# A change to a kernel

A Trainium2 kernel in Tile. Each change is traced through the code before it is run; then its result is given, and at the end why.

## The inputs

From the reference program:

~~~python
D_MODEL = 1024
BATCH = 1
SEQ = 512
DEPTH = 1
D_MIX = 2 * D_MODEL
D_ML = D_MIX // 2
N_ML_HEADS = 4
ML_HEAD_DIM = D_ML // N_ML_HEADS
QK_CONV = 4
ML_CHUNK = 128
D_CV = D_MIX - D_ML
CV_KERNEL = 31
N_IN = 2 * D_ML + D_ML + D_ML + 2 * N_ML_HEADS + 2 * D_CV
D_FF = ((8 * D_MODEL // 3 + 127) // 128) * 128
FFN_KERNEL = 3
N_MOD = 6
EPS = 1e-6
kernel_name = "hymba_style_mlstm_conformer_convffn_block"
_drawn_inputs = setup_inputs
def setup_inputs(seed: int = 0) -> dict:
    key = jax.random.key(seed)
    ks = jax.random.split(key, 24)
    def nrm(k, shape, scale):
        return jax.random.normal(k, shape, jnp.float32) * scale
    def gain(k, shape):
        return 1.0 + nrm(k, shape, 0.05)
    Ly = DEPTH
    fbias = jnp.linspace(3.0, 6.0, N_ML_HEADS, dtype=jnp.float32)[None, :] + nrm(ks[9], (Ly, N_ML_HEADS), 0.1)
    return {
        "x": nrm(ks[0], (BATCH, SEQ, D_MODEL), 1.0),
        "c": nrm(ks[1], (BATCH, D_MODEL), 1.0),
        "ada_w": nrm(ks[2], (Ly, D_MODEL, N_MOD * D_MODEL), 0.5 * D_MODEL ** -0.5),
        "ada_b": nrm(ks[3], (Ly, N_MOD * D_MODEL), 0.02),
        "mix_pre_g": gain(ks[4], (Ly, D_MODEL)),
        "mix_post_g": gain(ks[5], (Ly, D_MODEL)),
        "w_in": nrm(ks[6], (Ly, D_MODEL, N_IN), D_MODEL ** -0.5),
        "qk_conv_w": nrm(ks[7], (Ly, QK_CONV, 2 * D_ML), QK_CONV ** -0.5),
        "qk_conv_b": nrm(ks[8], (Ly, 2 * D_ML), 0.02),
        "igate_b": nrm(ks[10], (Ly, N_ML_HEADS), 0.1),
        "fgate_b": fbias,
        "ml_norm_g": gain(ks[11], (Ly, D_ML)),
        "cv_dw_w": nrm(ks[12], (Ly, CV_KERNEL, D_CV), CV_KERNEL ** -0.5),
        "cv_dw_b": nrm(ks[13], (Ly, D_CV), 0.02),
        "cv_ln_g": gain(ks[14], (Ly, D_CV)),
        "cv_ln_b": nrm(ks[15], (Ly, D_CV), 0.02),
        "w_out": nrm(ks[16], (Ly, D_MIX, D_MODEL), D_MIX ** -0.5),
        "ffn_pre_g": gain(ks[17], (Ly, D_MODEL)),
        "ffn_post_g": gain(ks[18], (Ly, D_MODEL)),
        "ffn_up": nrm(ks[19], (Ly, D_MODEL, 2 * D_FF), D_MODEL ** -0.5),
        "ffn_conv_w": nrm(ks[20], (Ly, FFN_KERNEL, 2 * D_FF), FFN_KERNEL ** -0.5),
        "ffn_conv_b": nrm(ks[21], (Ly, 2 * D_FF), 0.02),
        "ffn_down": nrm(ks[22], (Ly, D_FF, D_MODEL), D_FF ** -0.5),
    }
def setup_inputs(seed=0):
    import zlib
    import numpy as np
    out = dict(_drawn_inputs(seed))
    spreads = {}
    factors = {'mix_pre_g': 3.764,
     'mix_post_g': 3.507,
     'qk_conv_b': 64.0,
     'igate_b': 200.0,
     'ml_norm_g': 5.96,
     'cv_dw_b': 6.54,
     'cv_ln_g': 4.35,
     'cv_ln_b': 22.314,
     'ffn_pre_g': 3.004,
     'ffn_post_g': 3.99,
     'ffn_conv_b': 7.391}
    for name, (base, spread) in spreads.items():
        noise = np.random.default_rng([zlib.crc32(name.encode()), seed]).standard_normal(out[name].shape)
        drawn = base * np.exp(spread * noise) if base else spread * noise
        out[name] = __import__('jax').numpy.asarray(drawn.astype(out[name].dtype))
    for name, factor in factors.items():
        out[name] = (out[name] * factor).astype(out[name].dtype)
    return out
~~~

## The kernel

This version passes the check below. Parts that the changes do not touch are left out, as marked.

~~~python
from contextlib import ExitStack, contextmanager
import numpy as np
import concourse.bass as bass
import concourse.tile as tile
from concourse import mybir
from concourse._compat import with_exitstack
from concourse.masks import make_identity
F32 = mybir.dt.float32
F32R = mybir.dt.float32r
BF16 = mybir.dt.bfloat16
AF = mybir.ActivationFunctionType
ALU = mybir.AluOpType
PSUM = bass.MemoryType.PSUM
P = 128
D = 1024
T = 512
KT = D // P
NT = T // P
H = 4
# ... lines 20 to 23 left out
LATER = 100000
# ... lines 25 to 30 left out
RAWS = 2
# ... lines 32 to 44 left out
def decoder_layer(ctx, tc, w_glu0, x, xT, c, adaT, vecs, w_glu, w_qko, w_v0, w_v, w_out, w_os, w_up, w_down, out):
    nc = tc.nc
    V, S, G, PE = nc.vector, nc.scalar, nc.gpsimd, nc.tensor
    const = ctx.enter_context(tc.tile_pool(name="const", bufs=1))
    slots = ctx.enter_context(tc.tile_pool(name="slots", bufs=SLOTS))
    wpool = ctx.enter_context(tc.tile_pool(name="wpool", bufs=WSLOTS))
    raws = ctx.enter_context(tc.tile_pool(name="raws", bufs=RAWS))
    upool = ctx.enter_context(tc.tile_pool(name="upool", bufs=1))
    dram = ctx.enter_context(tc.tile_pool(name="dram", bufs=1, space=bass.MemoryType.DRAM))
    adas = ctx.enter_context(tc.tile_pool(name="adas", bufs=ADAS))
    vpool = ctx.enter_context(tc.tile_pool(name="vpool", bufs=2))
    cvs = ctx.enter_context(tc.tile_pool(name="cvs", bufs=CVS))
# ... lines 57 to 59 left out
    def in_order():
        traced = nc.cur_bb.bb.instructions
        first = traced[-1]
        yield
        a = next(i for i in reversed(range(len(traced))) if traced[i] is first) + 1
        last = {}
        for ins in traced[a:]:
            if ins.engine in (V.engine, S.engine, G.engine):
                if ins.engine in last:
                    tc.add_manual_dep(ins, last[ins.engine].name, mybir.DependencyInfo(mybir.DependencyClass.NoSync, mybir.DependencyReason.DATA),
                                      reason="program order")
                last[ins.engine] = ins
    def slot(name, dt=F32):
        return slots.tile([P, T], dt, tag="t", name=name)
    def mmbank(name):
        return psum.tile([P, T], F32, tag="mm", bufs=4, name=name)
    def atbank(name):
        return psum.tile([P, T], F32, tag="at", bufs=2, name=name)
    cspool = tc.tile_pool(name="cspool", bufs=1, space=PSUM)
    cps = cspool.__enter__().tile([P, D], F32, name="cps")
    cvpool = []
    def cvbank(name):
        return cvpool[0].tile([P, T], F32, tag="cv", name=name)
# ... lines 83 to 96 left out
    cb = const.tile([P, D], F32, name="cb")
# ... lines 98 to 100 left out
    xn = [[slot(f"xn{tt}_{hf}") for hf in range(2)] for tt in range(NT)]
    for tt in range(NT):
        for hf in range(2):
            (nc.scalar if hf else nc.sync).dma_start(xn[tt][hf], x[tt * P : (tt + 1) * P, hf * T : (hf + 1) * T])
    FIRST = VEC["mix_pre_g"][1]
    def vcol(name, i):
        a = VEC[name][0] + i
        return vec[:, a : a + 1]
    def vcols(name, i, n):
        a = VEC[name][0] + i
        return vec[:, a : a + n]
    for hf in range(2):
        PE.matmul(cps[:, hf * T : (hf + 1) * T], ones[:1, :], crow[hf][:1, :], start=True, stop=True)
    first_silu = const.tile([P, 1], F32, name="first_silu")
# ... lines 115 to 130 stand in the diff
                          reason="order on VectorE")
    def ada_done(a, b):
        V.tensor_tensor(out=mod[:, a:b], in0=mod[:, a:b], in1=vcols("ada_b", a, b - a), op=ALU.add)
    def w_split(src, name, pool=None, tag="w", eng=None, pin=None):
        n = src.shape[1]
        pool = pool or wpool
        hi = pool.tile([P, T], F32R, tag=tag, name=f"{name}h")
        lo = pool.tile([P, T], F32R, tag=tag, name=f"{name}l")
        S.activation(hi[:, :n], src, AF.Copy)
        op = (eng or G).tensor_tensor(out=lo[:, :n], in0=src, in1=hi[:, :n].bitcast(F32), op=ALU.subtract)
        if pin is not None:
            behind(op, pin)
        return hi, lo
    def w_load(view, name, pool=None, tag="w"):
        n = view.shape[1]
        r = raws.tile([P, 2048], F32, tag="raw", name=name)
        nc.sync.dma_start(r[:, :n], view)
        return [w_split(r[:, a : min(a + T, n)], f"{name}_{a}", pool, tag) for a in range(0, n, T)]
# ... lines 149 to 152 left out
    def mm3(ps, a, b, start, stop, onto=False):
        for n, (x, y) in enumerate(((a[0], b[0]), (a[0], b[1]), (a[1], b[0]))):
            PE.matmul(ps, x, y, start=start and n == 0, stop=stop and n == 2, skip_group_check=onto)
    def colsum(acc, n, name):
        ps = atbank(name)
# ... lines 158 to 160 left out
    def bcast(col, n, name, bank=atbank):
        ps = bank(name)
# ... lines 163 to 165 left out
    def rms_bcast(ps, n, scale, name, bank=atbank):
        m = n // P
        t = small.tile([P, NT], F32, tag="rt", name=f"{name}_t")
        V.tensor_scalar(out=t[:, :m], in0=ps[:, :m], scalar1=scale, scalar2=EPS, op0=ALU.mult, op1=ALU.add)
        r = small.tile([P, NT], F32, tag="rr", name=f"{name}_r")
        G.tensor_tensor(out=r[:, :m], in0=t[:, :m], in1=mhalf[:, :m], op=ALU.pow)
        return bcast(r, n, f"{name}_b", bank)
    def rms_factor(acc, n, scale, name):
        return rms_bcast(colsum(acc, n, f"{name}_s"), n, scale, name)
    RD = float(D) ** 0.5
    first = []
    def first_load(k):
        r = raws.tile([P, 2048], F32, tag="raw", name=f"ada{k}")
        for i in range(2):
            nc.sync.dma_start(r[:, i * D : (i + 1) * D], adaT[k][:, i * D : (i + 1) * D])
        first.append(r)
    first_load(0)
    nc.scalar.dma_start(vec[:, :FIRST], vecs[:, :FIRST])
    opening = in_order()
    opening.__enter__()
    xjunks = [slot(f"xjunk{hf}") for hf in range(2)]
    TURNED = KT // 2
    def x_turn(tt, xs):
        dg = slot(f"dg{tt}")[:, :P]
        V.tensor_scalar(out=dg, in0=ident, scalar1=xs[:, 1:], scalar2=None, op0=ALU.mult)
# ... lines 191 to 193 left out
    xT_ps = [mmbank(f"xT{j}") for j in range(TURNED)]
    rb_ps = atbank("rb")
    last = None
    for tt in range(NT):
        xsq = small.tile([P, 2], F32, tag="adap", name=f"xsq{tt}")
        S.activation(xjunks[0], xn[tt][0], AF.Square, accum_out=xsq[:, :1])
        V.scalar_tensor_tensor(out=xjunks[1], in0=xn[tt][1], scalar=1.0, in1=xn[tt][1], op0=ALU.mult, op1=ALU.mult, accum_out=xsq[:, 1:])
        if tt == 1:
            S.activation(cb, cps, AF.Silu)
            cspool.__exit__(None, None, None)
            cvpool.append(ctx.enter_context(tc.tile_pool(name="cvpool", bufs=2, space=PSUM)))
# ... lines 205 to 207 left out
        V.tensor_scalar(out=last[:, :1], in0=xsq[:, :1], scalar1=xsq[:, 1:], scalar2=D * EPS, op0=ALU.add, op1=ALU.add)
        G.tensor_tensor(out=last[:, 1:], in0=last[:, :1], in1=mhalf[:, :1], op=ALU.pow)
    x_turn(NT - 1, last)
    rb = slot("rb_s")
    S.activation(rb, rb_ps, AF.Copy)
    part = {}
    def ada_sum(k, i):
        if i == 0:
            part[k] = small.tile([P, 2], F32, tag="adap", name=f"adap{k}")
        junk = small.tile([P, D], BF16, tag="junk", bufs=1, name=f"junk{k}_{i}")
        V.scalar_tensor_tensor(out=junk, in0=first[k][:, i * D : (i + 1) * D], scalar=1.0, in1=cb, op0=ALU.mult, op1=ALU.mult,
# ... lines 219 to 222 left out
    V.tensor_scalar(out=bp1, in0=vcols("ada_b", 0, 2 * KT).rearrange("p (j two) -> p j two", two=2)[:, :, 0], scalar1=1.0, scalar2=None,
                    op0=ALU.add)
    g32 = const.tile([P, KT], F32, name="g32")
    V.tensor_scalar(out=g32, in0=vcols("mix_pre_g", 0, KT), scalar1=RD, scalar2=None, op0=ALU.mult)
    xr = [slot(f"xr{j}") for j in range(KT)]
    def x_out(j, eng):
        if eng is S:
            S.activation(xr[j], xT_ps[j], AF.Copy)
# ... lines 231 to 236 left out
    _, _, u = u_tiles("u")
    def make_u(j, src, n, gs, sh, rb, hi, lo, name):
        t = slots.tile([P, T], F32, tag="t", name=f"{name}t")[:, :n]
        V.scalar_tensor_tensor(out=t, in0=src, scalar=gs, in1=rb, op0=ALU.mult, op1=ALU.mult)
        S.activation(hi, t, AF.Identity, bias=sh)
        V.scalar_tensor_tensor(out=lo, in0=t, scalar=sh, in1=hi.bitcast(F32), op0=ALU.add, op1=ALU.subtract)
# ... lines 243 to 247 left out
    banks0 = [mmbank(f"glu{i}") if i < 4 else atbank(f"glu{i}") if i < 6 else cvbank(f"glu{i}") for i in range(G0)]
    def passes(wk, k, which):
        for a, b in ((0, 0), (1, 0), (0, 1)):
            for i in which:
                PE.matmul(banks0[i], blk(wk, i)[a], u[k][b], start=k == 0 and a == b, stop=False)
    for k in range(KT):
        wk = {}
        r = adas.tile([P, D], F32, tag="ada", name=f"wglu0_{k}")
# ... lines 256 to 265 left out
        V.tensor_scalar(out=gs, in0=part[k][:, :1], scalar1=bp1[:, k : k + 1], scalar2=g32[:, k : k + 1], op0=ALU.add, op1=ALU.mult)
        V.tensor_scalar(out=sh, in0=part[k][:, 1:], scalar1=vcol("ada_b", 2 * k + 1), scalar2=None, op0=ALU.add)
        hi, lo = u[k]
        if k == 0:
            wk[1] = w_split(r[:, T:], "wglu0_0_1", eng=V)
            S.activation(hi, xT_ps[0], AF.Identity, scale=gs, bias=sh)
            V.tensor_scalar(out=xr[0], in0=xT_ps[0], scalar1=gs, scalar2=sh, op0=ALU.mult, op1=ALU.add)
            V.tensor_tensor(out=lo, in0=xr[0], in1=hi.bitcast(F32), op=ALU.subtract)
            wk[0] = w_split(r[:, :T], "wglu0_0_0", eng=V)
# ... lines 275 to 281 left out
        if k >= TURNED:
            V.scalar_tensor_tensor(out=xr[k], in0=xr[k], scalar=gs, in1=rb, op0=ALU.mult, op1=ALU.mult)
        for b in range(2):
            wk[b] = w_split(r[:, b * T : (b + 1) * T], f"wglu0_{k}_{b}", eng=V)
# ... lines 286 to 292 left out
        if k < TURNED:
            V.tensor_tensor(out=lo, in0=xr[k], in1=hi.bitcast(F32), op=ALU.subtract)
        else:
            last_u = V.scalar_tensor_tensor(out=lo, in0=xr[k], scalar=sh, in1=hi.bitcast(F32), op0=ALU.add, op1=ALU.subtract)
# ... lines 297 to 304 left out
    for i, ps in enumerate(banks0):
        glu_ps[i // 2, i % 2] = ps
    def behind(op, other):
        tc.add_manual_dep(op.ins, other.ins.name, mybir.DependencyInfo(mybir.DependencyClass.NoSync, mybir.DependencyReason.DATA),
                          reason="order on VectorE")
# ... lines 310 to 312 left out
        S.activation(t, glu_ps[i, 1], AF.Tanh, scale=0.5)
        V.scalar_tensor_tensor(out=t, in0=t, scalar=1.0, in1=glu_ps[i, 0], op0=ALU.add, op1=ALU.mult)
# ... lines 315 to 328 left out
    behind(V.tensor_scalar(out=cvw, in0=vcols("cv_dw_w", 0, CK * KT), scalar1=0.5, scalar2=None, op0=ALU.mult), last_u)
# ... lines 330 to 333 left out
    def make_v(h):
# ... lines 335 to 337 left out
            r = raws.tile([P, 2048], F32, tag="raw", name=f"wv{h}_{q}")
# ... lines 339 to 346 left out
        va = vpool.tile([P, 2 * T + 8], dt, tag="vh", name=f"v{h}").rearrange("p (c n) -> p c n", c=NT)
# ... lines 348 to 353 left out
        banks = [mmbank(f"v{h}_{tt}") for tt in range(NT)]
        for tt, ps in enumerate(banks):
# ... lines 356 to 365 left out
    def pair(z, hi, lo, pin=None):
        S.activation(hi, z, AF.Copy)
        last_pair[0] = V.tensor_tensor(out=lo, in0=z, in1=hi.bitcast(F32), op=ALU.subtract)
        if pin is not None:
            behind(last_pair[0], pin)
        return hi, lo
    last_pair = [None]
    def conv4(ps, i, name):
        t = slot(f"{name}c")
        w = lambda tap: vcol("qk_conv_w", tap * 16 + i)
        S.activation(t, ps, AF.Identity, bias=vcol("qk_conv_b", i), scale=w(3))
        for d in range(1, 4):
            last_conv4[0] = V.scalar_tensor_tensor(out=t[:, d:], in0=ps[:, : T - d], scalar=w(3 - d), in1=t[:, d:], op0=ALU.mult, op1=ALU.add)
# ... lines 379 to 381 left out
    behind(V.tensor_scalar(out=ghalf, in0=vcols("ml_norm_g", 0, KT), scalar1=0.5, scalar2=None, op0=ALU.mult), last_u)
# ... lines 383 to 385 left out
    taps, acts = {}, {}
# ... lines 387 to 392 left out
    def head_proj(h, i):
        pieces, qs, ks, so = heads[h]
        ps = mmbank(f"qko{h}_{i}")
        proj(ps, pieces, i * KT)
        e = 2 * h + i % 2
        if i < 2:
            qs.append(conv4(ps, e, f"q{h}_{i}"))
        elif i < 4:
            ks.append(conv4(ps, 8 + e, f"k{h}_{i}"))
        else:
            t = slot(f"so{h}_{i}")
            last_act[0] = S.activation(t, ps, AF.Tanh, scale=0.5)
            so.append(t)
        taps[h, i], acts[h, i] = last_conv4[0], last_act[0]
        if (h, i) in CV_BEHIND:
            cv_block(CV_BEHIND[h, i], last_conv4[0])
    last_lo, last_hn = [None], [None]
    def attention(h):
        _, qs, ks, so = heads[h]
# ... lines 412 to 414 left out
        for cc in range(NT):
            n = NS[cc]
            sp = atbank(f"s{h}_{cc}")
# ... lines 418 to 422 left out
            V.scalar_tensor_tensor(out=E[h][cc], in0=sp[:, :n], scalar=DH**-0.5, in1=E[h][cc], op0=ALU.mult, op1=ALU.mult)
            if two:
                E[h][cc] = pair(E[h][cc], *halves_e[cc])
# ... lines 426 to 429 left out
        hn = [slot(f"hn{h}_{i}") for i in range(2)]
        for tt in range(NT):
            o = atbank(f"o{h}_{tt}")
            for cc in range(tt + 1):
                a = (tt - cc) * P
                if two:
                    (eh, el), (vh, vl) = [z[:, a : a + P] for z in E[h][cc]], vs[h][cc]
                    PE.matmul(o[:, : DH + 2], eh, vh, start=cc == 0, stop=False)
                    PE.matmul(o[:, :DH], eh, vl, start=False, stop=False)
                    PE.matmul(o[:, : DH + 2], el, vh, start=False, stop=cc == tt)
# ... lines 440 to 444 left out
            S.activation(hv, o[:, :DH], AF.Copy)
# ... lines 446 to 449 left out
        V.tensor_tensor(out=dm, in0=dm, in1=em[:, :, h], op=ALU.max)
        G.tensor_tensor(out=dm, in0=dm, in1=dm, op=ALU.mult)
        G.tensor_tensor(out=ssq, in0=ssq, in1=dm, op=ALU.add)
        G.tensor_tensor(out=fac, in0=ssq, in1=mhalf, op=ALU.pow)
        for tt in range(NT):
            hv = hn[tt // 2][:, (tt % 2) * DH : (tt % 2 + 1) * DH]
            last_hn[0] = V.tensor_scalar(out=hv, in0=hv, scalar1=fac[:, tt : tt + 1], scalar2=None, op0=ALU.mult)
        yield
        for e in range(2):
            tp = atbank(f"hT{h}_{e}")
# ... lines 460 to 463 left out
            V.scalar_tensor_tensor(out=t, in0=t, scalar=1.0, in1=tp, op0=ALU.add, op1=ALU.mult)
            hi, lo = slot(f"hh{h}_{e}", F32R), slot(f"hl{h}_{e}", F32R)
            g = ghalf[:, 2 * h + e : 2 * h + e + 1]
            S.activation(hi, t, AF.Copy, scale=g)
            last_lo[0] = V.scalar_tensor_tensor(out=lo, in0=t, scalar=g, in1=hi.bitcast(F32), op0=ALU.mult, op1=ALU.subtract)
            hy[2 * h + e] = (hi, lo)
    for _ in make_v(0):
        pass
    def g16(name):
        return const.tile([P, NT, H], F32, name=name)
    fpre = gz[:, :, H : 2 * H]
    fa, fe, fu, fl, fr, lf = (g16(f"g_{i}") for i in ("fa", "fe", "fu", "fl", "fr", "lf"))
    S.activation(fa, fpre, AF.Abs)
    S.activation(fe, fa, AF.Exp, scale=-1.0)
    V.tensor_scalar(out=fu, in0=fe, scalar1=1.0, scalar2=None, op0=ALU.add)
    S.activation(fl, fu, AF.Ln)
    V.reciprocal(fr, fu)
    V.scalar_tensor_tensor(out=fa, in0=fu, scalar=-1.0, in1=fe, op0=ALU.add, op1=ALU.subtract)
    V.tensor_tensor(out=fr, in0=fr, in1=fa, op=ALU.mult)
    V.tensor_tensor(out=fl, in0=fl, in1=fr, op=ALU.subtract)
    V.scalar_tensor_tensor(out=lf, in0=fpre, scalar=0.0, in1=fl, op0=ALU.min, op1=ALU.subtract)
# ... lines 485 to 490 left out
    E = [None] * H
# ... lines 492 to 494 left out
    rowsel = const.tile([P, H], F32R, name="rowsel")
    V.tensor_tensor(out=rowsel, in0=ident[:, :H], in1=ident[:, LOW : LOW + H], op=ALU.add)
    def make_E(h):
        mb = atbank(f"Mb{h}")
        PE.matmul(mb, rowsel[:, h : h + 1].to_broadcast([P, P]), Ms, start=True, stop=True)
        md = slot(f"Md{h}")
        V.tensor_tensor(out=md.rearrange("p (t m) -> p t m", t=NT), in0=mb.rearrange("p (t m) -> p t m", t=NT),
                        in1=cmask[:, None, :].to_broadcast([P, NT, P]), op=ALU.add)
# ... lines 503 to 512 left out
    fps = atbank("fcum")
    fv = fps[:, : NT * H].rearrange("p (t h) -> p t h", t=NT)
    for d in range(NT):
        PE.matmul(fps[:, d * H : NT * H], ones if d else tri, lf[:, : NT - d, :].rearrange("p t h -> p (t h)"), start=d == 0, stop=d == NT - 1)
    Fc, ga = g16("Fc"), g16("ga")
    V.tensor_copy(Fc, fv)
    V.tensor_tensor(out=ga, in0=gz[:, :, :H], in1=Fc, op=ALU.subtract)
    head_proj(0, 3)
    aps = atbank("aT")
    for tt in range(NT):
        PE.matmul(aps[:H, tt * P : (tt + 1) * P], ga[:, tt, :], ident, start=True, stop=True)
    Mr = slot("Mr")[:H, :]
    V.tensor_tensor_scan(out=Mr, data0=aps[:H, :], data1=zero[:H, :].to_broadcast([H, T]), initial=0.0, op0=ALU.max, op1=ALU.max)
    S.activation(Ms[:H, :], Mr, AF.Copy)
    V.tensor_tensor(out=Ms[LOW : LOW + H, :], in0=Mr, in1=Ms[:H, :].bitcast(F32), op=ALU.subtract)
    head_proj(0, 4)
    mps = atbank("mtok")
    mv = mps[:, : NT * H].rearrange("p (t h) -> p t h", t=NT)
    for tt in range(NT):
        PE.matmul(mv[:, tt, :], Mr[:, tt * P : (tt + 1) * P], ident[:H, :H], start=True, stop=True)
    em = g16("em")
    V.tensor_tensor(out=em, in0=Fc, in1=mv, op=ALU.add)
    S.activation(em, em, AF.Exp, scale=-1.0)
    V.tensor_scalar(out=em, in0=em, scalar1=EPS**0.5, scalar2=None, op0=ALU.mult)
    head_proj(0, 5)
    make_E(0)
# ... lines 539 to 549 stand in the diff
        rows = make(name) if make is not cvtile else [make(f"{name}r{hf}") for hf in range(2)]
        for hf, r in enumerate(rows):
            queue.dma_start(r, rows_d[i][hf * T : (hf + 1) * T].partition_broadcast(P))
        return rows
    def gain(i, first, g):
        V.scalar_tensor_tensor(out=gains[:, i * KT : (i + 1) * KT], in0=mod[:, first : first + KT], scalar=RD, in1=vcols(g, 0, KT),
                               op0=ALU.mult, op1=ALU.mult)
    x1_d = [[dram.tile([P, T], F32, tag=f"x1d{tt}_{hf}", name=f"x1d{tt}_{hf}") for hf in range(2)] for tt in range(NT)]
    def cvtile(name):
        return cvs.tile([P, T], F32, tag="cvs", name=name)
    def sq_sum(src, col, name):
        junk = small.tile([P, T], BF16, tag="junk", bufs=1, name=f"{name}junk")
        S.activation(junk, src, AF.Square, accum_out=col)
    def token_factor(sq, name):
        t = small.tile([P, 1], F32, tag="tt", name=f"{name}t")
        V.tensor_scalar(out=t, in0=sq[:, :1], scalar1=sq[:, 1:2], scalar2=D * EPS, op0=ALU.add, op1=ALU.add)
        r = small.tile([P, 1], F32, tag="tr", name=f"{name}r")
        G.tensor_tensor(out=r, in0=t, in1=mhalf[:, :1], op=ALU.pow)
        return r
    def tok(tt):
        return slice(tt * P, (tt + 1) * P)
    HT = T // 2
    KF = 12
    KA = 4
    sc2 = mod[:, 24:40].rearrange("p (j two) -> p j two", two=2)
    msq = const.tile([P, 2 * NT], F32, name="msq")
    def wo_rows(hf, a, b):
# ... lines 577 to 616 stand in the diff
            mm3(ps[q], tf[m][which][q], wf[which, m], m == 0 and which in ("p1", "p5"), m == 1, True)
    ys = [None] * KT
    ysum = const.tile([P, T], F32, name="ysum")
    ysq = const.tile([P, T], F32, name="ysq")
    last_tap = [None]
    def cv_block(j, behind=None):
        tc.cur_priority += LATER
        cp = cvbank(f"cv{j}")
        w = lambda tap: cvw[:, tap * KT + j : tap * KT + j + 1]
        S.activation(cp, cvx[j], AF.Identity, bias=vcol("cv_dw_b", j), scale=w(CK - 1))
        side = None
        for d in range(1, SIDE + 1):
            t = cvs.tile([P, T], F32, tag="cvs", name=f"cs{j}_{d}")
            if d == 1:
                V.memset(t[:, :d], 0.0)
            S.activation(t[:, d:], cvx[j][:, : T - d], AF.Copy, scale=w(CK - 1 - d))
# ... lines 633 to 636 left out
        for d in range(SIDE + 1, CK):
            last_tap[0] = V.scalar_tensor_tensor(out=cp[:, d:], in0=cvx[j][:, : T - d], scalar=w(CK - 1 - d), in1=cp[:, d:], op0=ALU.mult, op1=ALU.add)
            if behind is not None:
                tc.add_manual_dep(last_tap[0].ins, behind.ins.name, mybir.DependencyInfo(mybir.DependencyClass.NoSync, mybir.DependencyReason.DATA),
                                  reason="order on VectorE")
                behind = None
        y = cvx[j]
        S.activation(y, cp, AF.Copy)
        if side is not None:
            G.tensor_tensor(out=y, in0=y, in1=side, op=ALU.add)
        ys[j] = y
        if j:
            mean_of = ys[0] if j == 1 else ysum
            dl = cvtile(f"ydl{j}")
            V.scalar_tensor_tensor(out=dl, in0=mean_of, scalar=-1.0 / j, in1=y, op0=ALU.mult, op1=ALU.add)
# ... lines 652 to 656 left out
        tc.cur_priority -= LATER
    for j in range(5):
        cv_block(j, head0_tap if j == 4 else None)
    def norm_mean():
        tot = cvbank("ytot")
        PE.matmul(tot, ones, ysum, start=True, stop=True)
        dm = cvtile("ydm")
        V.scalar_tensor_tensor(out=dm, in0=tot, scalar=-1.0 / P, in1=ysum, op0=ALU.mult, op1=ALU.add)
        S.activation(dm, dm, AF.Square, scale=KT**-0.5)
        V.tensor_tensor(out=ysq, in0=ysq, in1=dm, op=ALU.add)
        for j in range(KT):
            V.scalar_tensor_tensor(out=ys[j], in0=tot, scalar=-1.0 / D, in1=ys[j], op0=ALU.mult, op1=ALU.add)
    yr = []
    def norm_sums():
        yr.append(colsum(ysq, T, "ry_s"))
    def norm_rows():
        yb = rms_bcast(yr[0], T, 1.0 / D, "ry", cvbank)
        for j in range(KT):
            V.tensor_tensor(out=ys[j], in0=ys[j], in1=yb, op=ALU.mult)
            S.activation(ys[j], ys[j], AF.Silu, bias=vcol("cv_ln_b", j), scale=vcol("cv_ln_g", j))
            if j >= KT // 2:
                continue
            hi, lo = slot(f"yh{j}", F32R), slot(f"yl{j}", F32R)
            S.activation(hi, ys[j], AF.Copy)
            V.tensor_tensor(out=lo, in0=ys[j], in1=hi.bitcast(F32), op=ALU.subtract)
            hy[KT + j] = (hi, lo)
    for h in range(H - 1):
        head_load(h + 1)
        steps = attention(h)
        if h == 0:
            head_proj(1, 0)
        next(steps)
        head_proj(h + 1, 1 if h == 0 else 0)
        next(steps)
        if h:
            head_proj(h + 1, 1)
        head_proj(h + 1, 2)
        next(steps)
        head_proj(h + 1, 3)
        next(steps)
        head_proj(h + 1, 4)
        next(steps)
        if h + 1 in SPLIT:
            for zs in heads[h + 1][1:3]:
                zs[:] = [pair(z, slot(f"qkh{h}", F32R), slot(f"qkl{h}", F32R)) for z in zs]
        head_proj(h + 1, 5)
# ... lines 703 to 708 stand in the diff
            pass
# ... lines 710 to 722 stand in the diff
    next(steps)
    mix_first(0)
    wraw = upool.tile([P, 2, 2048], F32, tag="uh", name="wo_raw")
# ... lines 726 to 795 stand in the diff
    V.scalar_tensor_tensor(out=gains[:, KT : 2 * KT], in0=sc2[:, :, 0], scalar=1.0, in1=vcols("ffn_pre_g", 0, KT), op0=ALU.add, op1=ALU.mult)
    V.tensor_scalar(out=gains[:, KT : 2 * KT], in0=gains[:, KT : 2 * KT], scalar1=RD, scalar2=None, op0=ALU.mult)
    V.tensor_copy(gains[:, 2 * KT : 3 * KT], sc2[:, :, 1])
    wo = [w for a in range(KA, KF, 4) for w in wo_rows(1, a, a + 4)]
    x1 = [[slot(f"x1_{tt}_{hf}") for hf in range(2)] for tt in range(NT)]
    for tt in range(NT):
        for hf in range(2):
            nc.sync.dma_start(x1[tt][hf], x[tok(tt), hf * T : (hf + 1) * T])
    u2h = upool.tile([P, 2, KT, HT], F32R, tag="uh", name="u2h")
    u2l = upool.tile([P, 2, KT, HT], F32R, tag="ul", name="u2l")
    uns = {}
    def chain_sums(tt):
        ps = banks[tt]
        sq_sum(ps, msq[:, 2 * tt + 1 : 2 * tt + 2], f"mixb{tt}")
        un = adas.tile([P, D], F32, tag="ada", name=f"un{tt}")
        uns[tt] = [un[:, :T], un[:, T:]]
        V.tensor_tensor(out=uns[tt][1], in0=ps, in1=g1r[1], op=ALU.mult)
        return token_factor(msq[:, 2 * tt : 2 * tt + 2], f"rm{tt}")
    def chain_x(tt, r):
        xsq = small.tile([P, 2], F32, tag="xsq", name=f"xsq{tt}")
        for hf, m in enumerate((mg[tt], uns[tt][1])):
            V.scalar_tensor_tensor(out=x1[tt][hf], in0=m, scalar=r, in1=x1[tt][hf], op0=ALU.mult, op1=ALU.add)
            sq_sum(x1[tt][hf], xsq[:, hf : hf + 1], f"x1_{tt}_{hf}")
        for hf, un in enumerate(uns[tt]):
            V.tensor_tensor(out=un, in0=x1[tt][hf], in1=gs2r[hf], op=ALU.mult)
        return token_factor(xsq, f"rf{tt}")
    def chain_u(tt, r):
        for hf, un in enumerate(uns[tt]):
            V.scalar_tensor_tensor(out=un, in0=un, scalar=r, in1=sh2r[hf], op0=ALU.mult, op1=ALU.add)
    turned = {}
    def turn_tile(tt):
        turned[tt] = [atbank(f"xT{tt}_{hf}") for hf in range(2)]
# ... lines 828 to 830 left out
    def turn_out(tt):
        for hf, tp in enumerate(turned[tt]):
# ... lines 833 to 835 left out
            S.activation(hi, part, AF.Copy)
            last_lo[0] = V.tensor_tensor(out=lo, in0=part, in1=hi.bitcast(F32), op=ALU.subtract)
    def mix_last(tt, a, b):
        for n_, k in enumerate(MIX[KA:KF]):
            if a <= n_ < b:
                mm3(banks[tt], (hy[k][0][:, tok(tt)], hy[k][1][:, tok(tt)]), wo[n_], False, n_ == KF - KA - 1, True)
    def raw_up(i):
        r = raws.tile([P, 2048], F32, tag="raw", name=f"wup{i}")
# ... lines 844 to 846 left out
    def up_split(i, r, pool, tag):
        q = len(up_w[i])
        up_w[i].append(w_split(r[:, q * T : (q + 1) * T], f"wup{i}_{q * T}", pool, tag, V))
    NE = 3
    early = []
    def up_half(th, i, only=None):
        for half, ps in enumerate(early[i]):
            if only not in (None, half):
                continue
            for k in range(KT):
                mm3(ps[:, th * HT : (th + 1) * HT], blk(up_w[i], half * KT + k), (u2h[:, th, k, :], u2l[:, th, k, :]), k == 0, k == KT - 1)
    up_w = {0: w_load(w_up[0], "wup0", slots, "t")}
    raw1 = raw_up(1)
    send_rows(KT, 2 * KT, nc.sync)
    gs2r = row(1, cvtile, "gs2", nc.sync)
    sh2r = row(2, cvtile, "sh2", nc.sync)
    raw2 = raw_up(2)
    early += [[mmbank(f"up{i}_{half}") for half in range(2)] for i in range(2)]
    with in_order():
        for tt in range(3):
            mix_last(tt, 0, KF - KA)
# ... lines 868 to 880 left out
        mix_last(3, 7, KF - KA)
# ... lines 882 to 895 left out
        early.append([cvbank(f"up2_{half}") for half in range(2)])
# ... lines 897 to 904 left out
    for tt in range(NT):
# ... lines 906 to 909 left out
    def conv3(ps, i, name):
        t = cvtile(f"{name}c")
        w = lambda tap: vcol("ffn_conv_w", tap * 44 + i)
        S.activation(t, ps, AF.Identity, bias=vcol("ffn_conv_b", i), scale=w(2))
        for d in range(1, 3):
            V.scalar_tensor_tensor(out=t[:, d:], in0=ps[:, : T - d], scalar=w(2 - d), in1=t[:, d:], op0=ALU.mult, op1=ALU.add)
        return t
    NM = NF // 2
    g2_d = [dram.tile([P, 3 * HT], F32, tag=f"g2d{m}", name=f"g2d{m}") for m in range(NM)]
    t2_d = [dram.tile([P, T], F32, tag=f"t2d{m}", name=f"t2d{m}") for m in range(NM)]
    pairs = []
    turn, held = [], [False]
# ... lines 922 to 925 left out
    def split(src, hi, lo):
        S.activation(hi, src, AF.Copy)
        behind_turn(V.tensor_tensor(out=lo, in0=src, in1=hi.bitcast(F32), op=ALU.subtract))
    def forms(m, F):
        a11, a21, a12, a22 = (F[:, b * HT : (b + 1) * HT] for b in range(4))
        s1, s2 = ysum[:, :HT], ysum[:, HT:]
        s4 = ysq[:, (m % 2) * HT : (m % 2 + 1) * HT]
        V.tensor_tensor(out=s1, in0=a21, in1=a22, op=ALU.add)
        V.tensor_tensor(out=a21, in0=a11, in1=a21, op=ALU.subtract)
        V.tensor_tensor(out=s2, in0=s1, in1=a11, op=ALU.subtract)
        V.tensor_tensor(out=s4, in0=a12, in1=s2, op=ALU.subtract)
        own = []
        for n, z in enumerate((F[:, :T], ysum)):
            hi, lo = slot(f"fh{m}_{n}", F32R), slot(f"fl{m}_{n}", F32R)
            split(z, hi, lo)
            own.append((hi, lo))
        pairs.append(own)
        nc.scalar.dma_start(g2_d[m][:, :T], F[:, T : 2 * T])
        nc.scalar.dma_start(g2_d[m][:, T:], s4)
    for i in range(NF):
        if i < NE:
            pa, pg = early[i]
        else:
            pieces = w_load(w_up[i], f"wup{i}")
            if i in (4, 8, 12, 16):
                ada_block(38 + i // 2, last_lo[0])
                ada_block(39 + i // 2, last_lo[0])
            if i == 19:
                ada_done(40, 48)
                gain(3, 40, "ffn_post_g")
                send_rows(3 * KT, KT)
                wide = adas.tile([P, D], F32, tag="ada", name="g2r")
                g2r = row(3, lambda n: [wide[:, :T], wide[:, T:]], "g2")
# ... lines 959 to 969 left out
            F = vpool.tile([P, 2 * T + 8], F32, tag="vh", name=f"F{i // 2}")
        V.tensor_tensor(out=F[:, (i % 2) * T : (i % 2 + 1) * T], in0=a, in1=g, op=ALU.mult)
# ... lines 972 to 976 left out
    p1 = [atbank(f"p1_{q}") for q in range(2)]
    p5 = [cvbank(f"p5_{q}") for q in range(2)]
    p6 = [mmbank(f"p6_{q}") for q in range(2)]
    p7 = [mmbank(f"p7_{q}") for q in range(2)]
    more = upool.tile([P, 2, 2048], F32, tag="uh", name="wdmore")
    kept = upool.tile([P, 5, 3 * HT], F32, tag="ul", name="g2kept")
    def wd_raw(m, n):
        return raws.tile([P, 2048], F32, tag="raw", name=f"wd{n}_{m}") if m % 4 < 2 else more[:, m % 2, :]
# ... lines 985 to 997 left out
    def forms1(m):
        r = loaded.pop(m)
        t3, b11, b12, b22 = (quarter(r, b) for b in range(4))
        V.tensor_tensor(out=t3, in0=b22, in1=b12, op=ALU.subtract)
        V.tensor_tensor(out=b12, in0=b12, in1=b11, op=ALU.subtract)
        V.tensor_tensor(out=b22, in0=b22, in1=b12, op=ALU.subtract)
# ... lines 1004 to 1013 left out
        behind_turn(V.tensor_tensor(out=quarter(r, 2), in0=quarter(r, 0), in1=quarter(r, 2), op=ALU.subtract))
# ... lines 1015 to 1029 left out
        ps, form, w = {"p1": (p1, a11, "b1"), "p5": (p5, s1, "t1"), "p7": (p7, s3, "t3"), "p6": (p6, s2, "t2")}[which]
# ... lines 1031 to 1049 left out
    for which in ("p1", "p5", "p6", "p7"):
# ... lines 1051 to 1071 left out
    def prod2(m, which, q):
        a12, a22, s4 = g2[m]
        ps, form, w = {"p2": (p1, a12, "b2"), "p3": (p5, s4, "b4"), "p4": (p7, a22, "t4")}[which]
# ... lines 1075 to 1080 left out
        V.tensor_tensor(out=sp5[q], in0=sp5[q], in1=g2r[1], op=ALU.mult)
# ... lines 1082 to 1086 left out
        held[0] = m >= G2A
# ... lines 1088 to 1103 left out
        for which in ("p2", "p3") if tt < 2 else ("p4",):
# ... lines 1105 to 1115 left out
        V.tensor_tensor(out=m, in0=last(tt, hf), in1=g2r[hf], op=ALU.mult)
# ... lines 1117 to 1120 left out
        V.scalar_tensor_tensor(out=m, in0=m, scalar=r, in1=xrs[tt][hf], op0=ALU.mult, op1=ALU.add)
# ... lines 1122 to 1151 left out
def _layout(i):
# ... lines 1153 to 1161 left out
    taps = lambda w: np.concatenate([vec(r) for r in w], 1)
# ... lines 1163 to 1175 left out
    wo = f("w_out")[0]
# ... lines 1177 to 1194 left out
def kernel(**inputs):
# ... lines 1196 to 1199 left out
    for name, a in _layout(inputs).items():
        arrays[f"in_{name}"] = a
        args.append(nc.dram_tensor(f"in_{name}", a.shape, mybir.dt.from_np(a.dtype), kind="ExternalInput").ap())
# ... lines 1203 to 1209 left out
~~~

## The check

Each version is built for the chip and then run in the instruction-level simulator with its race detector on. The run must end, and the outputs must be finite and agree with the reference within bounds. A version can fail by a data race, a semaphore race, a deadlock, NaN or inf, wrong values, a read of memory that it has not written, or a refusal by the build. The simulator fills memory that was never written with NaN and refuses most reads of bytes that still belong to an earlier tile. Tile gives a tile its slot at its first write; tiles of one tag take their slots in the order in which the code first writes them, while other ready work may be reordered; a deadlock over slots is found when the kernel is built.

## Change 1, to the kernel above

~~~diff
--- before.py
+++ after.py
@@ -115,16 +115,25 @@
     S.activation(first_silu, zero, AF.Silu)
     mod = const.tile([P, 48], F32, name="mod")
     spare = []
-    def ada_block(i, behind, asked=None):
-        j = (i - 30) % 6
-        if j < 4 and 30 <= i < 40:
+    def ada_load(i, asked=None):
+        j = (i - 30) % 5
+        if j < 4 and 30 <= i < 39:
             r = spare[0][:, 2 * j : 2 * j + 2, :].rearrange("p j t -> p (j t)")
+        elif i == 26:
+            r = vpool.tile([P, 2 * T + 8], F32, tag="vh", name=f"ada_{i}")[:, :D]
         else:
             r = adas.tile([P, D], F32, tag="ada", name=f"ada_{i}")
         d = nc.scalar.dma_start(r, adaT[i // 2][:, (i % 2) * D : (i % 2 + 1) * D])
         if asked is not None:
             tc.add_manual_dep(d.ins, asked.ins.name, mybir.DependencyInfo(mybir.DependencyClass.NoSync, mybir.DependencyReason.DATA),
                               reason="order on ScalarE")
+        ada_rows[i] = r
+    ada_rows = {}
+    def ada_block(i, behind, asked=None):
+        ada_load(i, asked)
+        ada_op(i, behind)
+    def ada_op(i, behind):
+        r = ada_rows[i]
         junk = small.tile([P, D], BF16, tag="junk", bufs=1, name=f"junk_{i}")
         t = V.scalar_tensor_tensor(out=junk, in0=r, scalar=1.0, in1=cb, op0=ALU.mult, op1=ALU.mult, accum_out=mod[:, i : i + 1])
         tc.add_manual_dep(t.ins, behind.ins.name, mybir.DependencyInfo(mybir.DependencyClass.NoSync, mybir.DependencyReason.DATA),
@@ -539,11 +548,15 @@
     RD = float(D) ** 0.5
     gains = const.tile([P, 4 * KT], F32, name="gains")
     rows_d = [dram.tile([D], F32, tag=f"row{i}", name=f"row_d{i}") for i in range(4)]
-    def send_rows(a, n, queue=nc.scalar, bank=None):
-        ps = (bank or (mmbank if a == KT else atbank))(f"gT{a}")
+    def send_rows(a, n, queue=nc.scalar):
+        send_turned(a, n, turn_rows(a, n, mmbank if a == KT else atbank), queue)
+    def turn_rows(a, n, bank):
+        ps = bank(f"gT{a}")
         PE.transpose(ps[:n, :P], gains[:, a : a + n], ident)
         t = slot(f"gTs{a}")[:, :P]
         V.tensor_copy(t[:n, :], ps[:n, :P])
+        return t
+    def send_turned(a, n, t, queue):
         for i in range(n // KT):
             queue.dma_start(rows_d[a // KT + i].rearrange("(j p) -> j p", p=P), t[i * KT : (i + 1) * KT, :])
     def row(i, make, name, queue=nc.scalar):
@@ -577,40 +590,42 @@
         return w_load(w_out[hf, :, a * T : b * T], f"wo{hf}_{a}")
     mixa = [mmbank(f"mixa{tt}") for tt in range(NT)]
     def mix_first(n):
-        if n % 4 == 0:
-            wo[0] = wo_rows(0, n, min(n + 4, 10))
+        if n in (0, 4):
+            wo[0] = wo_rows(0, n, n + 4)
         k = MIX[n]
         for tt, ps in enumerate(mixa):
             mm3(ps, (hy[k][0][:, tok(tt)], hy[k][1][:, tok(tt)]), wo[0][n % 4], n == 0, n == KF - 1)
-    def token_forms(za, zb, name, pin=None):
+    def token_sums(za, zb, name):
         sums, s4 = cvtile(f"os{name}"), cvtile(f"o4{name}")
         s1, s2 = sums[:, :HT], sums[:, HT:]
         V.tensor_tensor(out=s1, in0=za[:, HT:], in1=zb[:, HT:], op=ALU.add)
         V.tensor_tensor(out=za[:, HT:], in0=za[:, :HT], in1=za[:, HT:], op=ALU.subtract)
         V.tensor_tensor(out=s2, in0=s1, in1=za[:, :HT], op=ALU.subtract)
         V.tensor_tensor(out=s4[:, :HT], in0=zb[:, :HT], in1=s2, op=ALU.subtract)
-        a, c, b = (pair(z, slot(f"oh{name}{n}", F32R), slot(f"ol{name}{n}", F32R), pin) for n, z in (("a", za), ("s", sums), ("b", zb)))
-        t = slot(f"o4{name}t", F32R)
-        t = pair(s4[:, :HT], t[:, :HT], t[:, HT:], pin)
-        last_lo[0] = last_pair[0]
+        return {"a": za, "b": zb, "s": sums, "4": s4[:, :HT]}
+    def token_part(z, kinds, name):
         at = lambda z, h: [tuple(v[:, h * HT + q * P : h * HT + (q + 1) * P] for v in z) for q in range(2)]
-        return {"p1": at(a, 0), "p7": at(a, 1), "p2": at(b, 0), "p4": at(b, 1), "p5": at(c, 0), "p6": at(c, 1), "p3": at(t, 0)}
-    def row_forms(m):
+        out = {}
+        for n in kinds:
+            if n == "4":
+                t = slot(f"o4{name}t", F32R)
+                out["p3"] = at(pair(z[n], t[:, :HT], t[:, HT:]), 0)
+            else:
+                t = pair(z[n], slot(f"oh{name}{n}", F32R), slot(f"ol{name}{n}", F32R))
+                for h, which in enumerate({"a": ("p1", "p7"), "b": ("p2", "p4"), "s": ("p5", "p6")}[n]):
+                    out[which] = at(t, h)
+        return out
+    def row_part(which, m):
+        b = {"p1": 1, "p2": 0, "p6": 1, "p7": 2, "p3": 3, "p4": 0}.get(which)
+        z = ot1[m] if which == "p5" else wraw[m][:, b * T : (b + 1) * T]
+        wf[which, m] = w_split(z, f"o{which}_{m}", eng=V)
+    def row_sums(m):
         b21, b11, b12, b22 = (wraw[m][:, b * T : (b + 1) * T] for b in range(4))
-        t1 = cvtile(f"ot1_{m}")
-        V.tensor_tensor(out=t1, in0=b12, in1=b11, op=ALU.subtract)
-        wf["p1", m] = w_split(b11, f"ob1_{m}", eng=V, pin=last_hn[0])
-        wf["p5", m] = w_split(t1, f"ot1_{m}", eng=V, pin=last_hn[0])
-    def row_late(which, m):
-        b = {"p2": 0, "p6": 1, "p7": 2, "p3": 3, "p4": 0}[which]
-        z = wraw[m][:, b * T : (b + 1) * T]
-        if which == "p4":
-            behind(V.tensor_tensor(out=z, in0=z, in1=wraw[m][:, T : 2 * T], op=ALU.subtract), last_lo[0])
-        elif which == "p6":
-            t3 = wraw[m][:, 2 * T : 3 * T]
-            behind(V.tensor_tensor(out=t3, in0=wraw[m][:, 3 * T :], in1=t3, op=ALU.subtract), last_lo[0])
-            V.tensor_tensor(out=z, in0=z, in1=t3, op=ALU.add)
-        wf[which, m] = w_split(z, f"o{which}_{m}", eng=V, pin=last_lo[0])
+        V.tensor_tensor(out=b12, in0=b22, in1=b12, op=ALU.subtract)
+        V.tensor_tensor(out=b11, in0=b11, in1=b12, op=ALU.add)
+    def row_last(m):
+        b21, b11 = (wraw[m][:, b * T : (b + 1) * T] for b in range(2))
+        V.tensor_tensor(out=b21, in0=b21, in1=b11, op=ALU.subtract)
     def block(which, m):
         ps = {"p1": banks[2:], "p6": banks[2:], "p7": banks[2:], "p5": banks[:2], "p3": banks[:2], "p2": mixa[:2], "p4": mixa[2:]}[which]
         for q in range(2):
@@ -703,6 +718,12 @@
         make_E(h + 1)
         if h == H - 2:
             norm_mean()
+            tc.cur_priority += LATER
+            for i in range(16, 24):
+                ada_block(i, last_tap[0])
+            for i in range(24, 29):
+                ada_block(i, taps[H - 1, 1 if i < 27 else 3], acts[H - 1, 0 if i < 27 else 2])
+            tc.cur_priority -= LATER
         values = make_v(h + 1)
         next(values)
         for _ in steps:
@@ -710,13 +731,7 @@
         next(values)
         if h == H - 2:
             norm_sums()
-    tc.cur_priority += LATER
-    for i in range(16, 24):
-        ada_block(i, last_tap[0])
     ada_done(16, 24)
-    for i in range(24, 30):
-        ada_block(i, taps[H - 1, 1 if i < 26 else 3] if i < 28 else last_tap[0], acts[H - 1, (0, 2, 5)[(i - 24) // 2]])
-    tc.cur_priority -= LATER
     gain(0, 16, "mix_post_g")
     wo, tf, wf = {}, {}, {}
     steps = attention(H - 1)
@@ -726,70 +741,111 @@
     wraw = [wraw[:, m, :] for m in range(2)]
     next(steps)
     norm_rows()
-    tf[0] = token_forms(ys[4], ys[5], "0")
+    za = token_sums(ys[4], ys[5], "0")
+    tf[0] = token_part(za, "asb4", "0")
     spare.append(upool.tile([P, KT, T], F32, tag="ul", name="spare"))
     for n in range(1, 5):
         mix_first(n)
     for m, r in enumerate(wraw):
         nc.sync.dma_start(r, w_os[m])
-    send_rows(0, KT, nc.sync, cvbank)
+    rows0 = turn_rows(0, KT, cvbank)
     next(steps)
     mix_first(5)
     next(steps)
     mix_first(6)
-    next(steps)
-    tf[1] = token_forms(ys[6], ys[7], "1", last_hn[0])
-    for n in range(7, 10):
-        mix_first(n)
-    wide1 = vpool.tile([P, 2 * T + 8], F32, tag="vh", name="g1r")
-    g1r = row(0, lambda n: [wide1[:, :T], wide1[:, T : 2 * T]], "g1", nc.sync)
+    mid = wo_rows(0, 8, 10)
+    ot1 = []
     for m in range(2):
-        row_forms(m)
-    late = wo_rows(0, 10, KF)
-    for _ in steps:
-        pass
-    banks = [atbank(f"mixb{tt}") if tt < 2 else cvbank(f"mixb{tt}") for tt in range(NT)]
-    for which in ("p1", "p5"):
+        ot1.append(cvtile(f"ot1_{m}"))
+        V.tensor_tensor(out=ot1[m], in0=wraw[m][:, 2 * T : 3 * T], in1=wraw[m][:, T : 2 * T], op=ALU.subtract)
+    for i in range(29, 35):
+        ada_block(i, last_pair[0])
+    zb = token_sums(ys[6], ys[7], "1")
+    with in_order():
+        next(steps)
+        mix_first(7)
+        wo[0] = mid
+        for n in range(8, 10):
+            mix_first(n)
+        r10 = raws.tile([P, 2048], F32, tag="raw", name="wo10")
+        nc.sync.dma_start(r10[:, : 2 * T], w_out[0, :, 10 * T :])
+        send_turned(0, KT, rows0, nc.sync)
+        wide1 = vpool.tile([P, 2 * T + 8], F32, tag="vh", name="g1r")
+        g1r = row(0, lambda n: [wide1[:, :T], wide1[:, T : 2 * T]], "g1", nc.sync)
+        tf[1] = token_part(zb, "a", "1")
+        for which in ("p1", "p5"):
+            for m in range(2):
+                row_part(which, m)
+            if which == "p1":
+                tf[1].update(token_part(zb, "s", "1"))
+        wo[0] = [None, None] + [w_split(r10[:, n * T : (n + 1) * T], f"wo10_{n}", eng=V) for n in range(2)]
+        for i in range(35, 40):
+            ada_load(i)
+        for _ in steps:
+            pass
+        banks = [atbank(f"mixb{tt}") if tt < 2 else cvbank(f"mixb{tt}") for tt in range(NT)]
+        for which in ("p1", "p5"):
+            for m in range(2):
+                block(which, m)
+        for n in range(10, KF):
+            mix_first(n)
+        tf[1].update(token_part(zb, "b", "1"))
+        tf[1].update(token_part(zb, "4", "1"))
+        op1, op5 = ([cvtile(f"{n}_{q}") for q in range(2)] for n in ("op1", "op5"))
         for m in range(2):
-            block(which, m)
-    wo[0] = [None, None] + late
-    for n in range(10, KF):
-        mix_first(n)
-    op1, op5 = ([cvtile(f"{n}_{q}") for q in range(2)] for n in ("op1", "op5"))
-    for q in range(2):
-        S.activation(op1[q], banks[2 + q], AF.Copy)
-    for q in range(2):
-        S.activation(op5[q], banks[q], AF.Copy)
-    mg = [slot(f"mg{tt}") for tt in range(NT)]
-    for i in range(30, 40):
-        ada_block(i, last_lo[0])
-    def mix_done(tt, also):
-        V.tensor_tensor(out=mixa[tt], in0=mixa[tt], in1=also, op=ALU.add)
-        V.tensor_tensor(out=mg[tt], in0=mixa[tt], in1=g1r[0], op=ALU.mult)
-        sq_sum(mixa[tt], msq[:, 2 * tt : 2 * tt + 1], f"mixa{tt}")
-    for which in ("p2", "p6", "p4", "p7", "p3"):
+            row_part("p2", m)
+        for q in range(2):
+            S.activation(op1[q], banks[2 + q], AF.Copy)
         for m in range(2):
-            row_late(which, m)
-            block(which, m)
-        if which == "p6":
-            ou = vpool.tile([P, 2 * T + 8], F32, tag="vh", name="ou")
-            ou = [ou[:, q * T : (q + 1) * T] for q in range(2)]
-            for q in range(2):
-                S.activation(ou[q], banks[2 + q], AF.Copy)
-            for q in range(2):
-                V.tensor_tensor(out=banks[q], in0=banks[q], in1=ou[q], op=ALU.add)
-            for q in range(2):
-                mix_done(q, op1[q])
-        elif which == "p7":
-            op7 = [cvtile(f"op7_{q}") for q in range(2)]
-            for q in range(2):
-                S.activation(op7[q], banks[2 + q], AF.Copy)
-            for q in range(2):
-                V.tensor_tensor(out=banks[2 + q], in0=banks[2 + q], in1=op5[q], op=ALU.add)
-            for q in range(2):
-                mix_done(2 + q, op7[q])
+            block("p2", m)
+        for m in range(2):
+            row_sums(m)
+        for q in range(2):
+            S.activation(op5[q], banks[q], AF.Copy)
+        for m in range(2):
+            row_part("p6", m)
+            block("p6", m)
+        for m in range(2):
+            row_last(m)
+        for m in range(2):
+            row_part("p4", m)
+            block("p4", m)
+        ada_op(35, last_lo[0])
+        for m in range(2):
+            row_part("p7", m)
+        for m in range(2):
+            row_part("p3", m)
+        wo_r = raws.tile([P, 2048], F32, tag="raw", name="wo1_0")
+        nc.sync.dma_start(wo_r, w_out[1, :, : 4 * T])
+        ou = vpool.tile([P, 2 * T + 8], F32, tag="vh", name="ou")
+        ou = [ou[:, q * T : (q + 1) * T] for q in range(2)]
+        for q in range(2):
+            S.activation(ou[q], banks[2 + q], AF.Copy)
+        for m in range(2):
+            block("p7", m)
+        for q in range(2):
+            V.tensor_tensor(out=banks[q], in0=banks[q], in1=ou[q], op=ALU.add)
+        for m in range(2):
+            block("p3", m)
+        mg = [slot(f"mg{tt}") for tt in range(NT)]
+        wo = [w_split(wo_r[:, n * T : (n + 1) * T], f"wo1_{n}") for n in range(2)]
+        for tt in range(2):
+            V.tensor_tensor(out=mixa[tt], in0=mixa[tt], in1=op1[tt], op=ALU.add)
+        ada_op(36, last_lo[0])
+        op7 = [cvtile(f"op7_{q}") for q in range(2)]
+        for q in range(2):
+            S.activation(op7[q], banks[2 + q], AF.Copy)
+        for q in range(2):
+            V.tensor_tensor(out=banks[2 + q], in0=banks[2 + q], in1=op5[q], op=ALU.add)
+        wo += [w_split(wo_r[:, n * T : (n + 1) * T], f"wo1_{n}") for n in range(2, 4)]
+        for q in range(2):
+            V.tensor_tensor(out=mixa[2 + q], in0=mixa[2 + q], in1=op7[q], op=ALU.add)
+        for i in range(37, 40):
+            ada_op(i, last_lo[0])
+        for tt in range(NT):
+            V.tensor_tensor(out=mg[tt], in0=mixa[tt], in1=g1r[0], op=ALU.mult)
+            sq_sum(mixa[tt], msq[:, 2 * tt : 2 * tt + 1], f"mixa{tt}")
     ada_done(24, 40)
-    wo = wo_rows(1, 0, KA)
     for n_, k in enumerate(MIX[:KA]):
         for tt, ps in enumerate(banks):
             mm3(ps, (hy[k][0][:, tok(tt)], hy[k][1][:, tok(tt)]), wo[n_], False, False, True)
~~~

### Trace

1. The diff, hunk by hunk.
- Hunk 1 splits `ada_block` into `ada_load` and `ada_op`. The `spare` index becomes `(i - 30) % 5` for `30 <= i < 39`. Block 26 takes a `vpool` tile of tag "vh", the rest tag "ada".
- Hunk 2 splits `send_rows` into `turn_rows` and `send_turned`.
- Hunk 3: `mix_first` loads only at n = 0, 4. `token_forms` becomes `token_sums` and `token_part`. `row_forms` and `row_late` become `row_part`, `row_sums`, `row_last`. The pins go.
- Hunk 4 moves blocks 16..28 into the head loop at `h == H - 2`, before `make_v(h + 1)`.
- Hunk 5 removes them after the loop. `ada_done(16, 24)` stays.
- Hunk 6 reorders the out-projection, mostly under `in_order()`. It adds raws tiles `wo10` and `wo1_0`, blocks 29..34 early, loads 35..39, and their ops later.

2. Do the `spare` rows collide?
- i = 30..33 gives j = 0..3, so `spare`. i = 34 gives j = 4, so "ada".
- i = 35..38 gives j = 0..3 again. i = 39 fails `< 39`, so "ada".
- The view `2*j : 2*j+2` reaches index 8 = KT at most, 1024 columns.
- Loads 35..38 overwrite rows that ops 30..33 read, and those ops are traced earlier, so Tile orders the overwrite.
- `ada_op(35)`, `(36)` and `37..39` all follow their loads. `spare.append` precedes block 30.
- `mod` columns 24..39 are all written (24..28, 29..34, 35..39) before `ada_done(24, 40)`.

3. Do the names of the moved blocks exist? At h = 2, `head_proj(3, 0)` to `head_proj(3, 5)` are traced before `norm_mean()`, so `taps[3,1]`, `taps[3,3]`, `acts[3,0]` and `acts[3,2]` are set. `last_tap[0]` is the last conv block's tap, because `norm_mean` already uses all eight `ys`. `last_pair[0]` is set by `token_part(za, "asb4", "0")`.

4. Does `ada_26` close a cycle on "vh" (`bufs=2`)?
- The new write order is v2, ada_26, v3, g1r, ou.
- ada_26 needs v1 or v2 released. v1's readers, attention(1), are traced in trip h = 1.
- v3 then needs v2 or ada_26 released. ada_26's reader waits on its DMA, on `taps[3,1]`, and on the `junk` tile (`bufs=1`) behind ops 16..25.
- Those ops wait on `last_tap[0]` and `taps[3,1]`, all traced before `make_v(3)`. Nothing in that chain needs v3.
- v2's readers are in attention(2), which is also independent of v3.
- `wide1` is 4128 B per partition and fits the tag unchanged. It needs ada_26 gone, which it is. `ou` needs v3 gone, and all `o` matmuls are traced by `for _ in steps`.

5. Are the row forms still the same values? `wraw` is b21, b11, b12, b22.
- `ot1` = b12 − b11, as before. p1 splits b11, p2 splits b21.
- `row_sums` writes slot 2 = b22 − b12 and slot 1 = b11 + slot 2, matching the old "p6" branch. It follows the p1 split and `ot1`.
- `row_last` writes slot 0 = b21 − slot 1, after the p2 split. The old p4 also ran after p6 changed slot 1.
- p7 reads slot 2 and p3 reads slot 3, with the same index map. `.get("p5")` gives None, but that branch takes `ot1[m]`.
- `token_part` keeps the pairings a→p1/p7, b→p2/p4, s→p5/p6, 4→p3. Each `tf[1]` key is filled before its `block`.

6. Is each PSUM bank read and added in the old order?
- `banks[2:]`: p1 (start), copy to op1, p6, copy to ou, p7, copy to op7, add op5. This is unchanged.
- `banks[:2]`: p5 (start), copy to op5, add ou, p3. In the old loop p3 came last, after the add, as here.
- `mixa[:2]`: n = 0..11, p2, add op1. `mixa[2:]`: p4, add op7. Then `mg` and `sq_sum` read.
- The Trainium skill, "PSUM — Partial Sum Buffer", states that VectorE writes leave the written-bits alone. The bits were set by p5's matmuls over all T columns, so p3 adds onto the VectorE sum.

7. Do the `wo` indices match?
- `wo_rows(0, 4, 8)` serves n = 4..7. `mix_first(7)` precedes `wo[0] = mid`, and n = 8, 9 index 0, 1 of the two pieces of `mid`.
- `w_out[0, :, 10*T:]` goes to 2T columns, which fits KF = 12. n = 10, 11 index 2, 3.
- The list `wo` replaces the dict after the last `mix_first`. It holds four pieces, KA = 4, from `w_out[1, :, :4*T]`.

8. Does program order close a cycle over the "w" slots? Every split takes two tiles.
- Before `banks` exist, p1×2, p5×2 and wo10×2 are live: 12 tiles. The old code held the same six pairs at that point.
- New: `mid` (4 tiles) is split before `next(steps)`, while pieces of rows 4..7 live. That is at most 12 tiles, all freed by the PE work of `mix_first`.
- Later p7×2 and p3×2 (8 tiles) are written before `block("p7")`. If p4's tiles are still live the count is 12, and PE frees them unaided.
- wo1_0 and wo1_1 come after `block("p3")`, whose VectorE add is traced earlier. wo1_2 and wo1_3 bring the held count to 8.
- None of these points exceeds 12, and the old code already needed 12.

9. The raws pool (RAWS = 2) and the sync queue.
- The write order is wo0_4, wo0_8, wo10, wo1_0. Each is released by its splits.
- `wo10` needs wo0_4 released, whose splits precede it. `wo1_0` needs wo0_8 released, long done.
- `send_turned` reads `rows0`, and `row` reads `rows_d[0]` after it through a tracked DRAM tile.
- The `gT0` cv bank is released by its `tensor_copy`, before `banks[2:]` need both cv slots.

10. The `in_order()` chain. The helper filters by `ins.engine`, so the ScalarE-queue loads 35..39 may join the ScalarE chain.
- Loads 35..38 wait on ops 30..33, and load 39 waits on an "ada" slot freed by op 29 or 34.
- Those ops lie outside the block and wait on `last_pair[0]`, their DMAs, `junk`, an "ada" slot (29 and 34), and the "ul" slot. That slot's earlier tile is `u`, whose readers precede.
- The `junk` order is ops 29..34, 35, 36, 37..39, then `sq_sum`. On VectorE that is the traced order.
- `behind=last_lo[0]` points to an earlier instruction, so every edge runs forward.
- `banks[:2]` need the `hT` at-banks released, and their readers are traced before.

11. The "cvs" and "t" pools.
- `ot1`×2, os1 and o41 now live together, possibly with os0 and o40, whose pairs finish unaided. `ot1` and os1 are released before op1 and op5 are written.
- With o41 pending on `token_part(zb, "4")`, also traced earlier, op1, op5 and op7 make six, as before.
- In "t", `gTs0` is held longer (one more slot), `tf[1]` pairs are written later, and `mg` later too, so the later peak does not rise.
- CVS, SLOTS, WSLOTS, ADAS and the home of `cvx` are left out, so the margins cannot be counted.

12. Weighing. The values, the indices and the PSUM order agree with the old code, and no new tag or larger tile appears. The open risk is a slot deadlock under the strict order, in pools whose sizes are not printed. The printed lines show no cycle. The riskiest new access is `ada_26` in the two-slot "vh" tag. It closes no cycle there, because its reader waits for nothing that needs v3: its pin, `taps[H - 1, 1 if i < 27 else 3]`, precedes `make_v(h + 1)`. The forecast is a pass.

Verdict before the run: it passes the check (chance of passing: 66 in 100).

### Result

The version passed the check. It also gave the right result on a Trainium2 chip.

## Why change 1 passed

A near version deadlocked:

~~~text
DeadlockException: Deadlock detected!
Tile wo1_8_3953 (needed by I-3954, InstDMACopy from kernel.py::156) is waiting for a slot of tag 'raw' of pool 'raws' (bufs=2); all of that tag's slots are held by wo1_0_3806, wo1_4_3935.
Tile op5_1_3708 (needed by I-3740, InstActivation from kernel.py::803) is waiting for a slot of tag 'cvs' of pool 'cvs' (bufs=4); all of that tag's slots are held by o41_3524, op1_0_3705, op1_1_3706, op5_0_3707.
If the tiles on a line above must be live at the same time, raise bufs= for their tag or give some of them another tag.
  line 1260, in kernel: with tile.TileContext(nc, schedule_with_timeline_sim=True) as tc:
~~~

From that version to this one (the hunks that bear on the fault; 7 others are left out):

~~~diff
--- before.py
+++ after.py
@@ -790,6 +790,7 @@
         for n in range(10, KF):
             mix_first(n)
+        tf[1].update(token_part(zb, "b", "1"))
+        tf[1].update(token_part(zb, "4", "1"))
         op1, op5 = ([cvtile(f"{n}_{q}") for q in range(2)] for n in ("op1", "op5"))
-        tf[1].update(token_part(zb, "b", "1"))
         for m in range(2):
             row_part("p2", m)
@@ -810,11 +811,9 @@
             row_part("p4", m)
             block("p4", m)
-        ada_op(36, last_lo[0])
+        ada_op(35, last_lo[0])
         for m in range(2):
             row_part("p7", m)
-        tf[1].update(token_part(zb, "4", "1"))
         for m in range(2):
             row_part("p3", m)
-        ada_op(37, last_lo[0])
         wo_r = raws.tile([P, 2048], F32, tag="raw", name="wo1_0")
         nc.sync.dma_start(wo_r, w_out[1, :, : 4 * T])
~~~

The tight place is tag "cvs", which the message gives as `bufs=4`. The rule comes from the code and the message: `in_order()` chains the instructions of VectorE, ScalarE and GpSimd, each engine as traced, so a write that waits for a slot cannot get it from readers that stand behind that write in a chain.

`ot1`×2, `os1` and `o41` fill four slots, and then `op1`×2 and `op5`×2 need all four. The line `tf[1].update(token_part(zb, "4", "1"))`, placed before the `op1` and `op5` copies, holds the only readers of `o41` and frees its slot in time. `op7` then takes the slots of `op1`, whose readers `in1=op1[tt]` are traced before the `op7` copies.

The near version had that line after `row_part("p7", m)`. The copy into `op5_1` (I-3740) found the slots held by `o41`, `op1_0`, `op1_1` and `op5_0`. The ScalarE copy of `o41` in `pair` stood behind I-3740 in the chain. The VectorE readers of `op1` and `op5` stood behind splits whose ScalarE halves also follow I-3740. The "raw" line is likely a consequence, since the splits of `wo1_0` lie later in the same chain and those of `wo1_4` take their "w" tiles after them. The build found the cycle, so no program existed.

The original kernel paired `o41` inside `token_forms`, before these copies.

The trace in hindsight. Step 11 decided it: it noted that the reader of `o41` is "also traced earlier". Its count is false. "op1, op5 and op7 make six" cannot hold with four slots. The peak is four, and `op7` reuses the slots of `op1`. "Possibly with os0 and o40" would also be six; those two must be released first.

Step 12 ranked `ada_26` as riskiest, while the near version failed on "cvs".

Steps 8, 10 and 11 rested on unprinted pool sizes. Step 8's claim that the old code "already needed 12" does not follow: no `in_order()` covered those lines, so the p1 blocks could free their tiles before the splits of `late` were written. Step 10 guessed the slot for load 39 and the earlier "ul" tile. The build of this version settles these slot doubts, and the message gives four for "cvs" and two for "raw".

To carry over. When a change puts a block under a forced per-engine order, list the live tiles of each small tag at every first write. Check that a slot is freed by readers that do not stand behind that write, in a chain or by a dependency, and take the original kernel's forced peak as the only pool size that can be assumed.
